# A change to a kernel

A Trainium2 kernel in Tile. Each change is traced through the code before it is run; then its result is given, and at the end why.

## The inputs

From the reference program:

~~~python
D_MODEL = 1024
BATCH = 1
SEQ = 128
DEPTH = 1
DEC_BATCH = 1
DEC_SEQ = 512
PAST_LEN = 128
GRID_W = 64
FFT_GROUPS = 4
FFT_GC = 128
FFT_W = FFT_GROUPS * FFT_GC
SGU_GROUPS = 4
SGU_GC = 128
SGU_W = SGU_GROUPS * SGU_GC
SGU_CHUNK = 128
GLA_H = 4
GLA_DK = 128
GLA_DV = 256
GLA_LR = 16
GLA_GATE_NORM = 16.0
GLA_CHUNK = 64
D_FF = 2816
N_BRANCH = 3
N_ADA = 6
LN_EPS = 1e-5
SPLITS = [FFT_W, SGU_W, SGU_W, GLA_H * GLA_DK, GLA_H * GLA_DK, GLA_H * GLA_DV, GLA_H * GLA_DV, 2 * GLA_LR, N_BRANCH * D_MODEL]
D_IN = sum(SPLITS)
kernel_name = "hybrid_fourier_sgu_gla_diffusion_step"
_first_inputs = setup_inputs
_narrow_inputs = setup_inputs
~~~

The reference program's inputs, by name, type and shape:

~~~text
x_prompt: float32 [1, 128, 1024]
x_sample: float32 [1, 512, 1024]
state_gla: float32 [1, 1, 2, 4, 128, 256]
c: float32 [1, 1024]
c_ctx: float32 [1024]
w_in: float32 [1, 1024, 7712]
b_merge: float32 [1, 3, 1024]
w_fft_out: float32 [1, 512, 1024]
sgu_g: float32 [1, 512]
sgu_ws: float32 [1, 4, 128, 128]
sgu_b: float32 [1, 4, 128]
w_sgu_out: float32 [1, 512, 1024]
gla_w2: float32 [1, 2, 16, 512]
gla_b: float32 [1, 2, 512]
gla_norm_g: float32 [1, 256]
w_gla_out: float32 [1, 1024, 1024]
w_o: float32 [1, 1024, 1024]
ln1_g: float32 [1, 1024]
ln1_b: float32 [1, 1024]
w_ada: float32 [1, 1024, 6144]
b_ada: float32 [1, 6144]
w_up: float32 [1, 1024, 5632]
w_dw: float32 [1, 3, 3, 2816]
b_dw: float32 [1, 2816]
w_down: float32 [1, 2816, 1024]
ln2_g: float32 [1, 1024]
ln2_b: float32 [1, 1024]
~~~

## The kernel

This version passes the check below. Parts that the changes do not touch are left out, as marked.

~~~python
import math
from contextlib import ExitStack
import numpy as np
import concourse.bass as bass
import concourse.tile as tile
from concourse import mybir
from concourse._compat import with_exitstack
F32 = mybir.dt.float32
F32R = mybir.dt.float32r
I32 = mybir.dt.int32
U32 = mybir.dt.uint32
AF = mybir.ActivationFunctionType
ALU = mybir.AluOpType
PSUM = bass.MemoryType.PSUM
P = 128
D = 1024
KT = D // P
TP = 128
TS = 512
T = TP + TS
NT = T // P
H = 4
DK = 128
DV = 256
LR = 16
CH = 64
DFF = 2816
NF = DFF // P
PARTS = [range(0, 6), range(6, 14), range(14, 22)]
N_CHUNKS = 152
VL = DV + 2 * LR
LAG = 12
AHEAD = 2
HOOK = 2, 7
FFT_FILL = 8, 2
MANUAL3 = {mybir.EngineType.PE, mybir.EngineType.DVE, mybir.EngineType.Activation}
GRID_W = 64
GRID_H = TS // GRID_W
NFQ = 258
EPS = 1e-5
ALPHA = 2.0 ** 0.25
MAGIC = float(0x5F3759DF - 0x400000 - 0x40000000)
HALVES = ((0, 320), (320, 320))
TILES = ((0, 384), (384, 256))
C_A, C_U, C_SV, C_Q, C_K, C_V, C_R, C_LR, C_GM = 0, 512, 1024, 1536, 2048, 2560, 3584, 4608, 4640
PB_ADA, PB_MERGE, PB_GLAB, PB_GNORM, PB_SGUG, PB_BDW, PB_WDW = 0, 32, 56, 64, 66, 70, 92
N_PAR = PB_WDW + 9 * NF
CI_ID, CI_MF, CI_MB, CI_SB, CI_S2 = 0, 128, 256, 384, 640
N_CST = CI_S2 + 2
# ... lines 50 to 83 left out
        for nh in range(2):
# ... lines 85 to 88 left out
def pack_params(w):
    def cols(v):
        v = v.reshape(-1)
        return v.reshape(v.size // P, P).T
    ba = w["b_ada"].reshape(6, D)
    gb = w["gla_b"].reshape(2, H, DK)
    return np.concatenate(
        [cols(ba[1]), cols(ba[0]), cols(ba[4]), cols(ba[3]), cols(w["b_merge"]), cols(gb),
         cols(w["gla_norm_g"]), cols(w["sgu_g"]), cols(w["b_dw"]), cols(w["w_dw"])],
        axis=1,
    )
# ... lines 100 to 103 left out
    same = (m // CH) == (l // CH)
# ... lines 105 to 123 left out
def layer_kernel(ctx, tc, wst, wada, par, cst, ftab, ttab, cond, x, state, sgub, wst_t, rows, bg, y, snew):
    nc = tc.nc
    V, A, PE = nc.vector, nc.scalar, nc.tensor
    plan = {}
    names = {"n": 0}
    def nm(s):
        names["n"] += 1
        return f"{s}_{names['n']}"
    cp = ctx.enter_context(tc.tile_pool(name="cp", bufs=1))
    strm = ctx.enter_context(tc.tile_pool(name="strm", bufs=2))
    hp = ctx.enter_context(tc.tile_pool(name="hp", bufs=16))
    gop = ctx.enter_context(tc.tile_pool(name="gop", bufs=16))
    mp = ctx.enter_context(tc.tile_pool(name="mp", bufs=8))
    pps = ctx.enter_context(tc.tile_pool(name="pps", bufs=2, space=PSUM))
    p1s = ctx.enter_context(tc.tile_pool(name="p1s", bufs=4, space=PSUM))
    def ppt(s="pp"):
        return pps.tile([P, 2, 512], F32, tag="pp", name=nm(s))
    def p1t(s="p1"):
        return p1s.tile([P, 512], F32, tag="p1", name=nm(s))
    def ht():
        return hp.tile([P, T], F32R, tag="h", name=nm("h"))
    def got(dt=F32R):
        return gop.tile([P, T], dt, tag="go", name=nm("go"))
    def mt():
        return mp.tile([P, T], F32, tag="m", name=nm("m"))
    def pv(pp):
        return pp[:, :, 0:320]
    def tv(t):
        return t.rearrange("p (a b) -> p a b", a=2)
    def low(out, src, hi):
        V.tensor_tensor(out, src, hi.bitcast(F32), op=ALU.subtract)
    def raw_chunk(src):
        r = strm.tile([P, 1024], F32, tag="raw", name=nm("raw"))
        nc.sync.dma_start(out=r, in_=src)
        return r
    def ada_chunk(pool, i):
        r = pool.tile([P, 4 * NFQ], F32, tag="rawa", bufs=2, name=nm("rawa"))
        nc.sync.dma_start(out=r[:, 0:1024], in_=wada[i])
        return r
    def raw_weights(*spec):
        i = plan.setdefault(spec, len(plan))
        return raw_chunk(wst[i])
    def chunk(*spec):
        return split(raw_weights(*spec))
    def split(r):
        wh = strm.tile([P, 1024], F32R, tag="wh", bufs=4, name=nm("wh"))
        wl = strm.tile([P, 1024], F32R, tag="wl", bufs=4, name=nm("wl"))
        A.copy(wh, r)
        low(wl, r, wh)
        return wh, wl
    def mm3(out, l, r, start, stop):
        PE.matmul(out, lhsT=l[0], rhs=r[0], start=start, stop=False)
        PE.matmul(out, lhsT=l[0], rhs=r[1], start=False, stop=False)
        PE.matmul(out, lhsT=l[1], rhs=r[0], start=False, stop=stop)
    def sl(pair, s):
        return pair[0][:, s], pair[1][:, s]
    def proj_cm(pp, w, acts, off=0):
        for _ in proj_steps(pp, w, acts, off):
            pass
    def proj_steps(pp, w, acts, off=0):
        n = len(acts)
        for o, (g0, gn) in zip((pp[:, 0], pp[:, 1]), HALVES):
            for k in range(n):
                mm3(o[:, 0:gn], sl(w, slice(off + k * P, off + (k + 1) * P)),
                    sl(acts[k], slice(g0, g0 + gn)), k == 0, k == n - 1)
                yield
    def proj_step(banks, w, acts, k):
        for o, (g0, gn) in zip(banks, HALVES):
            mm3(o[:, 0:gn], sl(w, slice(k * P, (k + 1) * P)), sl(acts[k], slice(g0, g0 + gn)),
                k == 0, k == KT - 1)
    def newton_steps(pool, var, n, pre, scale=1.0):
        hv = pool.tile([P, n], F32, tag=pre + "hv", name=nm(pre + "hv"))
        yy = pool.tile([P, n], F32, tag=pre + "y", name=nm(pre + "y"))
        tt = pool.tile([P, n], F32, tag=pre + "t", name=nm(pre + "t"))
# ... lines 198 to 213 left out
    def newton(pool, var, n, pre, scale=1.0):
        yy, steps = newton_steps(pool, var, n, pre, scale)
        for _ in steps:
            pass
        return yy
    def weave(*streams):
        streams = [iter(s_) for s_ in streams]
        while streams:
            for s_ in list(streams):
                try:
                    f = next(s_)
                except StopIteration:
                    streams.remove(s_)
                    continue
                if f is not None:
                    f()
    def stats(pool, src, pre):
        n = src.shape[1] // 512
        st = pool.tile([P, n, 6], F32, tag=pre + "st", name=nm(pre + "st"))
        mv = pool.tile([P, 2], F32, tag=pre + "mv", name=nm(pre + "mv"))
        for i in range(n):
            V.bn_stats(st[:, i, :], src[:, i * 512:(i + 1) * 512])
        V.bn_aggr(mv, st.rearrange("p a b -> p (a b)"))
        return mv[:, 0:1], newton(pool, mv[:, 1:2], 1, pre)
    def bc(ap, n):
        return ap.to_broadcast(list(ap.shape[:-1]) + [n])
    cs_t = cp.tile([P, N_CST], F32, name="cst")
    par_t = cp.tile([P, N_PAR], F32, name="par")
# ... lines 242 to 245 left out
    selb = cp.tile([P, 256], F32R, name="selb")
    half = cp.tile([P, 26], F32, name="half")
    mod = cp.tile([P, 2, KT, 4], F32, name="mod")
    csil = cp.tile([P, KT, 32], F32, name="csil")
    Tz = [cp.tile([P, P], F32, name=f"tz{i}") for i in range(2)]
    Uz = [cp.tile([P, P], F32, name=f"uz{i}") for i in range(2)]
    def pcol(base, i):
        return par_t[:, base + i:base + i + 1]
    def ada_cm(pool, which, j, raws, pa=None):
# ... lines 255 to 262 left out
        part = pool.tile([P, 256], F32, tag="adap", bufs=2, name=nm("adap"))
        A.copy(part, pa[:, 0:256])
        def spread():
            pb = pa[:, 256:260]
            for i in range(2):
                PE.matmul(pb[:, 2 * i:2 * i + 2], lhsT=part[:, i * P:(i + 1) * P], rhs=sel2,
                          start=True, stop=True)
            V.tensor_scalar(mod[:, which, j, 0:2], pb[:, 0:2], pcol(PB_ADA, 16 * which + j), 1.0,
                            op0=ALU.add, op1=ALU.add)
            V.tensor_scalar(mod[:, which, j, 2:4], pb[:, 2:4], pcol(PB_ADA, 16 * which + 8 + j), None,
                            op0=ALU.add)
        return spread
    def ada_row(pool, out, which, n0):
        pas, parts = {}, {}
        def step(g, nh, load):
            if g == 0:
                pas[nh] = p1t("adar")
            pa = pas[nh]
            for i, r in enumerate(load(n0 + nh * 4 + g)):
                PE.matmul(pa[32 * g:32 * g + 32, :], lhsT=csil[:, 2 * g + i, :], rhs=r,
                          start=(i == 0), stop=(i == 1))
        def take(nh):
            parts[nh] = pool.tile([P, 512], F32, tag="adar", bufs=2, name=nm("adar"))
            if nh:
                V.tensor_copy(parts[nh], pas[nh])
            else:
                A.copy(parts[nh], pas[nh])
        def finish(nh):
            part = parts[nh]
            brow = pool.tile([2, 512], F32, tag="brow", bufs=1, name=nm("brow"))
            nc.sync.dma_start(out=brow, in_=bg[which, nh * 512:(nh + 1) * 512].partition_broadcast(2))
            hi = pool.tile([P, 512], F32R, tag="adah", bufs=1, name=nm("adah"))
            lo = pool.tile([P, 512], F32R, tag="adal", bufs=1, name=nm("adal"))
            V.tensor_tensor(part[0:2, :], part[0:2, :], brow, op=ALU.add)
            A.copy(hi, part)
            low(lo, part, hi)
            for cd in range(2):
                pb = p1t("adab")
                PE.matmul(pb, lhsT=selb[:, cd * P:(cd + 1) * P], rhs=hi, start=True, stop=False)
                PE.matmul(pb, lhsT=selb[:, cd * P:(cd + 1) * P], rhs=lo, start=False, stop=True)
                A.copy(out[:, cd, nh * 512:(nh + 1) * 512], pb)
        return step, take, finish
    def ada_halves(r):
        return [r[:, i * 512:(i + 1) * 512] for i in range(2)]
    def ada_pair(i):
        pair = [mt()[:, 0:512] for _ in range(2)]
        for e, r in enumerate(pair):
            nc.sync.dma_start(out=r, in_=wada[i, :, e * 512:(e + 1) * 512])
        return pair
    def norm_stats(pool, a, sums, junk, pre):
        nmu = pool.tile([P, 1], F32, tag=pre + "nmu", name=nm(pre + "nmu"))
        ssq = pool.tile([P, 1], F32, tag=pre + "ssq", name=nm(pre + "ssq"))
        if len(sums) == 2:
            V.tensor_scalar(nmu, sums[0], sums[1], -1.0 / D, op0=ALU.add, op1=ALU.mult)
        else:
            V.tensor_scalar(nmu, sums[0], -1.0 / D, None, op0=ALU.mult)
        A.activation(junk, a, AF.Square, bias=nmu, accum_out=ssq)
        return nmu, newton(pool, ssq, 1, pre, 1.0 / D)
    def modulate(hi, tmp, src, which, k, cd, eng):
        sc = mod[:, which, k, cd:cd + 1]
        sh = mod[:, which, k, 2 + cd:3 + cd]
        A.activation(hi, src, AF.Identity, bias=sh, scale=sc)
        if eng is A:
            A.activation(tmp, src, AF.Identity, bias=sh, scale=sc)
        else:
            V.tensor_scalar(tmp, src, sc, sh, op0=ALU.mult, op1=ALU.add)
    A.preload_act_table_set("natural_log_exp_and_others")
    first = {}
    with tc.tile_pool(name="p0", bufs=1, reuse_waits="tile") as p0:
        xa = p0.tile([P, NT, D], F32, name="xa")
        cc = p0.tile([P, KT, 2], F32, name="cc")
        ce = p0.tile([P, KT, 2], F32, name="ce")
        zero = p0.tile([P, P], mybir.dt.bfloat16, name="zero")
        raws = {}
        def load_ada(k):
            for i in range(2):
                r = p0.tile([P, 1024], F32, tag="wa", bufs=6, name=nm("wa"))
                nc.sync.dma_start(out=r, in_=wada[2 * k + i])
                raws[k, i] = r
        def load_first(name, spec):
            r = raw_weights(*spec)
            wh = strm.tile([P, 1024], F32R, tag="wh", bufs=4, name=nm("wh"))
            wl = strm.tile([P, 1024], F32R, tag="wl", bufs=4, name=nm("wl"))
            first[name] = wh, wl
            fill[name] = r
# ... lines 348 to 370 left out
        def col(tag, n=1):
            return p0.tile([P, n], F32, name=nm(tag))
        def fill_h(name):
            A.copy(first[name][0], fill[name])
        def fill_l(name):
            low(first[name][1], fill[name], first[name][0])
        def turn_x(t):
            pp = ppt("xT")
            flat = pp.rearrange("p a b -> p (a b)")
            for k in range(KT):
                PE.transpose(flat[:, k * P:(k + 1) * P], xa[:, t, k * P:(k + 1) * P], ident)
            return flat
        def turn_halves(t):
            out = [p1t("xT"), p1t("xT")]
            for k in range(KT):
                PE.transpose(out[k // 4][:, (k % 4) * P:(k % 4 + 1) * P], xa[:, t, k * P:(k + 1) * P], ident)
            return out
        def warm(o, n):
            for _ in range(n):
                PE.matmul(o[:, 0:P], lhsT=zero, rhs=zero, start=True, stop=True)
        def make_h(k):
            tmp = p0.tile([P, T], F32, tag="htmp", bufs=2, name=nm("htmp"))
            hi, lo = ht(), ht()
            c = slice(k * P, (k + 1) * P)
            modulate(hi[:, 0:TP], tmp[:, 0:TP], xa[:, 0, c], 0, k, 0, V)
            v4 = lambda a: a[:, TP:].rearrange("p (t n) -> p t n", n=P)
            modulate(v4(hi), v4(tmp), xa[:, 1:NT, c], 0, k, 1, V)
            low(lo, tmp, hi)
            h.append((hi, lo))
        def bn(t):
            st = p0.tile([P, 2, 6], F32, name=nm("st"))
            mv = col("mv", 2)
            ops = [lambda i=i: V.bn_stats(st[:, i, :], xa[:, t, i * 512:(i + 1) * 512]) for i in range(2)]
            return mv, ops + [lambda: V.bn_aggr(mv, st.rearrange("p a b -> p (a b)"))]
        def sums(t):
            s_ = col("sum")
            junk = p0.tile([P, D], mybir.dt.bfloat16, tag="junk", bufs=1, name=nm("junk"))
            A.activation(junk, xa[:, t, :], AF.Identity, accum_out=s_)
            return s_, col("nmu"), col("var")
        def squares(t, s_, nmu, var):
            V.tensor_scalar(nmu, s_, -1.0 / (32 * D), None, op0=ALU.mult)
            junk = p0.tile([P, D], mybir.dt.bfloat16, tag="junk", bufs=1, name=nm("junk"))
            A.activation(junk, xa[:, t, :], AF.Square, bias=nmu, scale=1.0 / 32, accum_out=var)
        def apply_v(t, mu, rs):
            V.tensor_scalar(xa[:, t, :], xa[:, t, :], mu, rs, op0=ALU.subtract, op1=ALU.mult)
        def apply_a(t, nmu, rs):
            V.tensor_scalar(nmu, nmu, 32.0, rs, op0=ALU.mult, op1=ALU.mult)
            A.activation(xa[:, t, :], xa[:, t, :], AF.Identity, bias=nmu, scale=rs)
        ada = lambda k: ada_cm(p0, 0, k, [raws[k, i] for i in range(2)])
        with tc.manual_schedule(engines=MANUAL3):
# ... lines 421 to 429 left out
            mv0, ops = bn(0)
            weave(ops)
            r0, st = newton_steps(p0, mv0[:, 1:2], 1, "s0")
            weave(st, [lambda: V.tensor_scalar(ce, ce, 1.0, None, op0=ALU.add), lambda: V.reciprocal(ce, ce),
                       lambda: V.tensor_tensor(csil[:, :, 0:2], cc, ce, op=ALU.mult), None, None, None,
                       lambda: squares(1, *s1)])
# ... lines 436 to 438 left out
            mv2, ops = bn(2)
            weave(ops)
            r1, st1 = newton_steps(p0, s1[2], 1, "s1")
            r2, st2 = newton_steps(p0, mv2[:, 1:2], 1, "s2")
            mv4, ops = bn(4)
            weave(st1, st2, [None, lambda: squares(3, *s3)] + ops)
            apply_a(1, s1[1], r1)
            A.copy(xa[:, 0, :], t0)
            warm(wm, 72)
            r3, st3 = newton_steps(p0, s3[2], 1, "s3")
            r4, st4 = newton_steps(p0, mv4[:, 1:2], 1, "s4")
            weave([lambda: apply_v(2, mv2[:, 0:1], r2)], st3, st4)
            t2 = turn_halves(2)
            t1 = turn_x(1)
# ... lines 453 to 472 left out
            def v_step(k):
                w, c = first[f"vl{k // 3}"], k % 3 * VL
                for t in range(NT):
                    mm3(vb[t][:, 0:VL], sl(h[k], slice(t * P, (t + 1) * P)), sl(w, slice(c, c + VL)),
                        k == 0, k == KT - 1)
            def q_step(k):
                proj_step((qb[:, 0], qb[:, 1]), first["q"], h, k)
            def refill(name):
                fill_h(name)
                fill_l(name)
# ... lines 483 to 516 left out
    def more(n):
        while n and fill:
            try:
                next(fill[0])
                n -= 1
            except StopIteration:
                fill.pop(0)
    def run(g):
        for _ in g:
            pass
    def gate_steps(branch, j, pool=None):
        w = chunk("cm", "w_in", C_GM + branch * D + j * P)
        pp = ppt("gm")
        yield from proj_steps(pp, w, h)
        g = pool.tile([P, T], F32, tag="gate", bufs=3, name=nm("gate")) if pool else mt()
        A.activation(tv(g), pv(pp), AF.Tanh, bias=half[:, branch * 8 + j:branch * 8 + j + 1], scale=0.5)
        opened[branch, j] = g
    def gate(pool, branch, j):
        if (branch, j) not in opened:
            run(gate_steps(branch, j, pool))
        return opened.pop((branch, j))
    oT = []
    with tc.tile_pool(name="pg", bufs=1, reuse_waits="tile") as pg:
        def tmp_t():
            return pg.tile([P, T], F32, tag="tmp", bufs=3, name=nm("tmp"))
        def c10(t):
            return t.rearrange("p (c l) -> p c l", l=CH)
        def c5(t):
            return t.rearrange("p (s c l) -> p s c l", c=2, l=CH)
# ... lines 546 to 576 left out
        def gates(hd, dirs=range(2)):
            for d in dirs:
                run(gate_chain(hd, d))
        def scaled(hd, which, banks):
            s_, store = ((DK ** -0.5, qs), (1.0, ks))[which]
            dst = pg.tile([P, T], F32, tag="qk"[which], bufs=2, name=nm("qk"))
            store[hd] = dst
            if isinstance(banks, tuple):
                for o, (g0, gn) in zip(banks, HALVES):
                    A.mul(dst[:, g0:g0 + gn], o[:, 0:gn], s_)
            else:
                A.mul(tv(dst), pv(banks), s_)
        def proj_qk(hd, which, w=None):
            if w is None:
                w = chunk("cm", "w_in", (C_Q, C_K)[which] + hd * DK)
            pp = ppt("qkp")
            yield from proj_steps(pp, w, h)
            scaled(hd, which, pp)
        def keep_v(t, o, copy):
            vt = pg.tile([P, DV], F32, tag=f"v{t}", bufs=2, name=nm("v"))
            copy(vt, o)
            return vt
# ... lines 599 to 613 left out
        def proj_r(hd, i):
            w = early.pop(("r", hd, i), None) or chunk("cm", "w_in", C_R + hd * DV + i * P)
            pp = ppt("rp")
            yield from proj_steps(pp, w, h)
            sr = pg.tile([P, T], F32, tag="silr", bufs=2, name=nm("silr"))
            A.activation(tv(sr), pv(pp), AF.Tanh, scale=0.5)
            V.scalar_tensor_tensor(tv(sr), tv(sr), 1.0, pv(pp), op0=ALU.add, op1=ALU.mult)
            sils[hd, i] = sr
        def prepare_steps(hd):
            q, k = qs.pop(hd), ks.pop(hd)
            qx = pg.tile([P, NT, 6, CH], F32, tag="qx", name=nm("qx"))
# ... lines 625 to 627 left out
            for d in range(2):
                last = c10(g_[d])[:, :, CH - 1:CH] if d == 0 else c10(g_[d])[:, :, 0:1]
                dl.append(tmp_t())
                de.append(pg.tile([P, 2 * NT, 1], F32, tag="dec", bufs=4, name=nm("dec")))
# ... lines 632 to 644 left out
            for d in range(2):
                d2 = pg.tile([P, NT, 1], F32, tag="dec2", bufs=4, name=nm("dec2"))
# ... lines 647 to 661 left out
        def prepare(hd):
            run(prepare_steps(hd))
        os2 = {}
        def attend(hd, hooks=()):
# ... lines 666 to 668 left out
            S = [{}, {}]
            for d in range(2):
                s0 = pg.tile([P, DV], F32, tag=f"S{d}{1 if d == 0 else 4}", name=nm("S"))
# ... lines 672 to 674 left out
            def turn(s):
                p1 = p1t("kdTp")
                for d in range(2):
                    PE.transpose(p1[:, d * P:(d + 1) * P], kds[d][:, s * P:(s + 1) * P], ident)
                kdT[s] = pg.tile([P, 256], F32, tag="kdT", bufs=4, name=nm("kdT"))
                A.copy(kdT[s], p1[:, 0:256])
            def advance(d, s):
                p1 = p1t("dS")
                PE.matmul(p1[:, 0:DV], lhsT=kdT[s][:, d * P:(d + 1) * P], rhs=v[s], start=True, stop=True)
                if s == 0:
                    so = pg.tile([P, DV], F32, tag="jk", bufs=1, name=nm("so"))
                    A.copy(so, p1[:, 0:DV])
                    nc.sync.dma_start(out=snew[d, hd], in_=so)
                else:
                    n = s + 1 if d == 0 else s - 1
                    sn = pg.tile([P, DV], F32, tag=f"S{d}{n}", name=nm("S"))
                    V.scalar_tensor_tensor(sn, S[d][s], dec2[d][:, s], p1[:, 0:DV], op0=ALU.mult, op1=ALU.add)
                    S[d][n] = sn
            ats = {}
            def scores(s):
# ... lines 695 to 704 left out
                at = pg.tile([P, P], F32, tag="at", bufs=2, name=nm("at"))
                V.tensor_tensor(at, tz, uz, op=ALU.add)
                ats[s] = at
            ms = pg.tile([P, NT], F32, tag="ms", bufs=2, name=nm("ms"))
            os_ = {}
            def output(s):
                po = p1t("op")
                PE.matmul(po[:, 0:DV], lhsT=ats[s], rhs=v[s], start=True, stop=(s == 0))
                if s:
                    PE.matmul(po[:, 0:DV], lhsT=qx[:, s, 0:2, :], rhs=S[0][s], start=False, stop=False)
                    PE.matmul(po[:, 0:DV], lhsT=qx[:, s, 4:6, :], rhs=S[1][s], start=False, stop=True)
                ot = pg.tile([P, DV], F32, tag=f"o{s}", name=nm("o"))
                V.tensor_copy(ot, po[:, 0:DV])
                jk = pg.tile([P, DV], F32, tag="jk", bufs=1, name=nm("jk"))
                A.activation(jk, po[:, 0:DV], AF.Square, scale=1.0 / 16, accum_out=ms[:, s:s + 1])
                os_[s] = ot
            def go(*ops):
                for f, *a_ in ops:
                    f(*a_)
                more(1)
                hooks["n"] = hooks.get("n", 0) + 1
                if hooks["n"] in hooks:
                    gates(*hooks[hooks["n"]])
                    more(1)
# ... lines 729 to 834 left out
    def merge(g, pp, j):
        if len(m) <= j:
            m.append(g)
            V.scalar_tensor_tensor(tv(g), tv(g), 1.0, pv(pp), op0=ALU.add, op1=ALU.mult)
        else:
            V.scalar_tensor_tensor(tv(g), tv(g), 1.0, pv(pp), op0=ALU.add, op1=ALU.mult)
            V.tensor_tensor(m[j], m[j], g, op=ALU.add)
    with tc.tile_pool(name="pf", bufs=1, reuse_waits="tile") as pf:
# ... lines 843 to 848 left out
        ft = pf.tile([P, 512], F32, name="ftab")
        nc.sync.dma_start(out=ft, in_=ftab)
        csh = pf.tile([P, 256], F32R, name="csh")
        csl = pf.tile([P, 256], F32R, name="csl")
# ... lines 853 to 855 left out
        for i in range(2):
            r = pf.tile([P, 4 * NFQ], F32, tag="rawa", bufs=2, name=nm("ttr"))
            nc.sync.dma_start(out=r, in_=ttab[i])
            a = pf.tile([P, 4 * NFQ], F32R, name=f"tth{i}")
            b = pf.tile([P, 4 * NFQ], F32R, name=f"ttl{i}")
# ... lines 861 to 866 left out
        def mix_in(g):
            w = chunk("cm", "w_in", C_A + g * P)
            pp = ppt("fa")
            yield from proj_steps(pp, w, h)
            ah = pf.tile([P, T], F32R, tag="ah", bufs=1, name=nm("ah"))
            al = pf.tile([P, T], F32R, tag="al", bufs=1, name=nm("al"))
            A.copy(tv(ah), pv(pp))
            low(tv(al), pv(pp), tv(ah))
            mixed[g] = ah, al
        def channel_dft(g):
            pq = {}
            for t in (1, 2, 3, 4, 0):
# ... lines 879 to 882 left out
                if t == 0:
                    pr = pf.tile([P, 256], F32, tag="pq0", bufs=1, name=nm("pq0"))
                    A.copy(pr, p1[:, 0:256])
                    pq[t] = pr
                else:
                    ph = pf.tile([P, 256], F32R, tag=f"pqh{t}", bufs=1, name=nm("pqh"))
                    pl = pf.tile([P, 256], F32R, tag=f"pql{t}", bufs=1, name=nm("pql"))
# ... lines 890 to 893 left out
        def token_dft(pq):
            aft = pf.tile([P, T], F32, tag="aft", bufs=1, name=nm("aft"))
# ... lines 896 to 907 left out
            us = pf.tile([P, NFQ], F32, tag="us", bufs=1, name=nm("us"))
# ... lines 909 to 927 left out
        w2_ = None
        for j in range(KT):
            ada_cm(pf, 1, j, [ada_chunk(pf, 16 + 2 * j + i) for i in range(2)])()
            g = gate(pf, 0, j)
            if j % 2 == 0:
                w2_ = chunk("cm2", "w_fft_out", j * P)
            pp = ppt()
            proj_cm(pp, w2_, af, off=(j % 2) * 512)
            merge(g, pp, j)
    wo = {}
    def wide(*spec):
        r = raw_weights(*spec)
        out = []
        for nh in range(2):
            c = r[:, nh * 512:(nh + 1) * 512]
            hi, lo = got()[:, 0:512], got()[:, 0:512]
            A.copy(hi, c)
            low(lo, c, hi)
            out.append((hi, lo))
        return out
    def halves(w):
        return [sl(w, slice(i * 512, (i + 1) * 512)) for i in range(2)]
    def wo_wide(kk):
        wo[kk] = wide("tm", "w_o", 0, 1024, kk)
    def wo_chunk(kk):
        wo[kk] = halves(chunk("tm", "w_o", 0, 1024, kk))
    late = ctx.enter_context(tc.tile_pool(name="late", bufs=1, reuse_waits="tile"))
    g1 = late.tile([P, 2, D], F32, tag="g12", name="g1")
    ada_step, ada_take, ada_finish = ada_row(late, g1, 0, 32)
    with tc.tile_pool(name="psg", bufs=1, reuse_waits="tile") as pq_:
        wsT = pq_.tile([P, 4, P], F32, name="wsT")
        nc.sync.dma_start(out=wsT, in_=wst_t)
        sb_bc = pq_.tile([P, 4, P], F32, name="sbbc")
        nc.sync.dma_start(out=sb_bc, in_=sgub.partition_broadcast(P))
        wv = [chunk("tm", "w_in", C_SV, 512, 2 * g) for g in range(4)]
        vn = []
        for t in range(NT):
            p1 = p1t()
            for kk in range(KT):
                c0 = (kk % 2) * 512
                mm3(p1, sl(h[kk], slice(t * P, (t + 1) * P)), sl(wv[kk // 2], slice(c0, c0 + 512)),
                    kk == 0, kk == KT - 1)
            vt = pq_.tile([P, 512], F32, tag=f"sv{t}", name=nm("sv"))
            A.activation(vt, p1, AF.Gelu_apprx_tanh)
            mu, rs = stats(pq_, vt, "sg")
            V.tensor_scalar(vt, vt, mu, rs, op0=ALU.subtract, op1=ALU.mult)
            vn.append(vt)
        pr = []
        for g in range(4):
            w = chunk("cm", "w_in", C_U + g * P)
            pp = ppt()
            proj_cm(pp, w, h)
            u = pq_.tile([P, T], F32, tag="u", bufs=2, name=nm("u"))
            A.activation(tv(u), pv(pp), AF.Gelu_apprx_tanh)
            pm = ppt()
            flat = pm.rearrange("p a b -> p (a b)")
            for t in range(NT):
                PE.matmul(flat[:, t * P:(t + 1) * P], lhsT=vn[t][:, g * P:(g + 1) * P], rhs=wsT[:, g, :],
                          start=True, stop=True)
            vm = pq_.tile([P, T], F32, tag="vm", bufs=2, name=nm("vm"))
            sb = sb_bc[:, g:g + 1, :].to_broadcast([P, NT, P])
            V.scalar_tensor_tensor(vm.rearrange("p (n q) -> p n q", q=P),
                                   flat[:, 0:T].rearrange("p (n q) -> p n q", q=P),
                                   pcol(PB_SGUG, g), sb, op0=ALU.mult, op1=ALU.add)
            V.tensor_tensor(u, u, vm, op=ALU.mult)
            hi, lo = got(), got()
            A.copy(hi, u)
            low(lo, u, hi)
            pr.append((hi, lo))
        for j in range(KT):
            ada_step(j % 4, j // 4, lambda i: ada_halves(ada_chunk(pq_, i)))
            if j % 4 == 3:
                ada_take(j // 4)
                ada_finish(j // 4)
            g = gate(pq_, 1, j)
            if j % 2 == 0:
                w2_ = chunk("cm2", "w_sgu_out", j * P)
            pp = ppt()
            proj_cm(pp, w2_, pr, off=(j % 2) * 512)
            merge(g, pp, j)
            if j >= 5 and j < 7:
                wo_wide(j - 5)
    mm_ = []
    for j in range(KT):
        hi, lo = ht(), ht()
        A.mul(hi, m[j], 0.5)
        V.scalar_tensor_tensor(lo, m[j], 0.5, hi.bitcast(F32), op0=ALU.mult, op1=ALU.subtract)
        mm_.append((hi, lo))
    accp = ctx.enter_context(tc.tile_pool(name="acc", bufs=1, reuse_waits="tile"))
    acc = [accp.tile([P, D], F32, name=f"acc{t}") for t in range(NT)]
    h2 = []
    xn = {}
    up = {}
    landed = {}
    with tc.tile_pool(name="pl", bufs=1, reuse_waits="tile") as pl:
        lng = pl.tile([P, D], F32, name="lng")
        lnb = pl.tile([P, D], F32, name="lnb")
        nc.sync.dma_start(out=lng, in_=rows[0].partition_broadcast(P))
        nc.sync.dma_start(out=lnb, in_=rows[1].partition_broadcast(P))
        pso = {}
        def mix(t, order, part=range(KT)):
            if part[0] == 0:
                pp = ppt("wo")
                pso[t] = [pp[:, 0], pp[:, 1]]
            for n in part:
                kk = order[n]
                for nh in range(2):
                    mm3(pso[t][nh], sl(mm_[kk], slice(t * P, (t + 1) * P)), wo[kk][nh], n == 0, n == KT - 1)
        sums = {}
        def evac(t, part=range(2)):
            cd = 0 if t == 0 else 1
            if part[0] == 0:
                xt = pl.tile([P, D], F32, tag="xr", bufs=2, name=nm("xr"))
                nc.sync.dma_start(out=xt, in_=x[t * P:(t + 1) * P, :])
                sums[t] = pl.tile([P, 3], F32, tag="sums", bufs=3, name=nm("sums")), xt
            sm_, xt = sums[t]
            a = acc[t]
            for nh in part:
                c = slice(nh * 512, (nh + 1) * 512)
                V.tensor_tensor(a[:, c], pso[t][nh], g1[:, cd, c], op=ALU.mult)
                V.scalar_tensor_tensor(a[:, c], xt[:, c], ALPHA, a[:, c], op0=ALU.mult, op1=ALU.add,
                                       accum_out=sm_[:, nh:nh + 1])
        def norm(t):
            a = acc[t]
            sm_, xt = sums[t]
            nm2 = pl.tile([P, 1], F32, tag="nm2", bufs=2, name=nm("nm2"))
            for pre in ("s1", "s2"):
                nmu = pl.tile([P, 1], F32, tag=pre + "nmu", bufs=2, name=nm(pre + "nmu"))
                ssq = pl.tile([P, 1], F32, tag=pre + "ssq", bufs=2, name=nm(pre + "ssq"))
                if pre == "s1":
                    V.tensor_scalar(nmu, sm_[:, 0:1], sm_[:, 1:2], -1.0 / D, op0=ALU.add, op1=ALU.mult)
                else:
                    V.tensor_scalar(nmu, sm_[:, 2:3], -1.0 / D, None, op0=ALU.mult)
                yield
                A.activation(xt, a, AF.Square, bias=nmu, accum_out=ssq)
                if pre == "s1":
                    V.scalar_tensor_tensor(a, a, nmu, lng, op0=ALU.add, op1=ALU.mult)
                yield
                rs, steps = newton_steps(pl, ssq, 1, pre + str(t % 2), 1.0 / D)
                yield from steps
                if pre == "s1":
                    V.scalar_tensor_tensor(a, a, rs, lnb, op0=ALU.mult, op1=ALU.add, accum_out=sm_[:, 2:3])
                    yield
            V.tensor_tensor(nm2, nmu, rs, op=ALU.mult)
            yield
            xn[t] = [mt(), mt()] if t < 3 else [xt[:, 0:512], xt[:, 512:]]
            for nh in range(2):
                if nh == 0 or t < 3:
                    A.activation(xn[t][nh][:, 0:512], a[:, nh * 512:(nh + 1) * 512], AF.Identity, bias=nm2, scale=rs)
                else:
                    V.tensor_scalar(xn[t][nh][:, 0:512], a[:, nh * 512:(nh + 1) * 512], nmu, rs,
                                    op0=ALU.add, op1=ALU.mult)
        def turn_xn(t0, t1, ks):
            n = (t1 - t0) * P
            p1 = p1t("xT2")
            for i, k in enumerate(ks):
                for t in range(t0, t1):
                    PE.transpose(p1[:, i * n + (t - t0) * P:i * n + (t - t0 + 1) * P],
                                 xn[t][k // 4][:, (k % 4) * P:(k % 4 + 1) * P], ident)
            return {k: p1[:, i * n:(i + 1) * n] for i, k in enumerate(ks)}
        def channel(t0, t1, k, src, eng):
            n = (t1 - t0) * P
            c = slice(t0 * P, t1 * P)
            if k == len(h2):
                h2.append((got(), got()))
            tmp = pl.tile([P, 256], F32, tag="htmp", bufs=4, name=nm("htmp"))
            hi, lo = h2[k]
            modulate(hi[:, c], tmp[:, 0:n], src[k], 1, k, 0 if t0 == 0 else 1, eng)
            low(lo[:, c], tmp[:, 0:n], hi[:, c])
        def open_up(j, i):
            if j == 2:
                r = raw_weights("cm", "w_up", i * DFF + j * P)
                w = []
                for e in range(2):
                    hi, lo = ht(), ht()
                    A.copy(hi[:, 0:512], r[:, e * 512:(e + 1) * 512])
                    low(lo[:, 0:512], r[:, e * 512:(e + 1) * 512], hi[:, 0:512])
                    w += [sl((hi, lo), slice(n * P, (n + 1) * P)) for n in range(4)]
                up[j, i] = w, []
                return
            w = chunk("cm", "w_up", i * DFF + j * P)
            if j == 0:
                pp = ppt("up")
                up[j, i] = w, [pp[:, 0], pp[:, 1]]
            else:
                up[j, i] = w, [p1t("up")]
        def land(j, i, gi):
            if (j, i) not in landed:
                landed[j, i] = mt()
            g0, gn = TILES[gi]
            A.copy(landed[j, i][:, g0:g0 + gn], up[j, i][1][gi][:, 0:gn])
        def first_up(gi, i, ks=range(KT), js=range(2)):
            g0, gn = TILES[gi]
            for k in ks:
                for j in js:
                    w, o = up[j, i]
                    if gi == len(o):
                        o.append(p1t("up"))
                    mm3(o[gi][:, 0:gn], w[k] if j == 2 else sl(w, slice(k * P, (k + 1) * P)),
                        sl(h2[k], slice(g0, g0 + gn)), k == 0, k == KT - 1)
        for kk in range(4, KT):
            wo_chunk(kk)
        for kk in range(2, 4):
            wo_wide(kk)
        for t in range(NT - 1):
            mix(t, [0, 1, 4, 5, 6, 7, 2, 3])
            if t < 3:
                evac(t)
                weave(norm(t))
        order = [4, 5, 6, 7, 0, 1, 2, 3]
        t0 = lambda k, e: channel(0, 1, k, x0, e)
        t1 = lambda k, e: channel(1, 3, k, x1, e)
        def tick(n):
            for _ in range(n):
                for g in list(back):
                    if next(g, back) is back:
                        back.remove(g)
        with tc.manual_schedule(engines=MANUAL3):
            mix(4, order, range(0, 6))
            evac(3)
            for j in range(2):
                open_up(j, 0)
            x0 = turn_xn(0, 1, range(4))
            x1 = turn_xn(1, 3, (0, 1))
            x1.update(turn_xn(1, 3, (2, 3)))
            mix(4, order, range(6, KT))
            for k in range(4):
                t0(k, A)
                t1(k, V)
            first_up(0, 0, range(0, 1))
            x0 = turn_xn(0, 1, range(4, KT))
            first_up(0, 0, range(1, 2))
            x1 = turn_xn(1, 3, (4, 5))
            first_up(0, 0, range(2, 3))
            x1.update(turn_xn(1, 3, (6, 7)))
            evac(4, (0,))
            for k in (4, 5):
                t0(k, A)
                t1(k, V)
            open_up(0, 1)
            for k in (6, 7):
                t0(k, A)
                t1(k, V)
            first_up(0, 0, range(3, KT))
            evac(4, (1,))
            open_up(1, 1)
            land(1, 0, 0)
            g2 = late.tile([P, 2, D], F32, tag="g12", name="g2")
            ada_step, ada_take, ada_finish = ada_row(late, g2, 1, 40)
            first_up(0, 1)
            back = [norm(3), norm(4)]
            tick(2)
            open_up(2, 0)
            for g in range(4):
                ada_step(g, 0, ada_pair)
            first_up(0, 0, range(KT), (2,))
            tick(9)
            open_up(2, 1)
            land(1, 1, 0)
            ada_take(0)
            first_up(0, 1, range(KT), (2,))
            tick(3)
            land(2, 0, 0)
            tick(99)
            def last_channels(k):
                x3 = turn_xn(3, 5, (k, k + 1))
                for e in range(2):
                    channel(3, 5, k + e, x3, V if e else A)
            for k in range(0, KT, 2):
                last_channels(k)
                if k == 2:
                    land(2, 1, 0)
            for g in range(4):
                ada_step(g, 1, ada_pair)
            first_up(1, 0, range(KT), (0,))
            first_up(1, 1, range(KT), (0,))
            ada_take(1)
            for j in (1, 2):
                for i in range(2):
                    first_up(1, i, range(KT), (j,))
        for j in range(3):
            for i in range(2):
                land(j, i, 1)
                if j == 0:
                    land(j, i, 0)
        for nh in range(2):
            ada_finish(nh)
    with tc.tile_pool(name="pu", bufs=1, reuse_waits="tile") as pu:
        lng = pu.tile([P, D], F32, name="lng2")
        lnb = pu.tile([P, D], F32, name="lnb2")
        nc.sync.dma_start(out=lng, in_=rows[2].partition_broadcast(P))
        nc.sync.dma_start(out=lnb, in_=rows[3].partition_broadcast(P))
        def expand(j):
            at = []
            for i in range(2):
                if (j, i) in landed:
                    a = landed.pop((j, i))
                else:
                    a = mt()
                    w = chunk("cm", "w_up", i * DFF + j * P)
                    pp = ppt("up")
                    proj_cm(pp, w, h2)
                    A.copy(tv(a), pv(pp))
                at.append(a)
            a, gt = at
            cv = mt()
            def tap(r, c):
                return pcol(PB_WDW, (r * 3 + c) * NF + j)
            V.tensor_scalar(cv, a, tap(1, 1), pcol(PB_BDW, j), op0=ALU.mult, op1=ALU.add)
            for c, (o0, o1, i0) in ((0, (1, TP, 0)), (2, (0, TP - 1, 1))):
                V.scalar_tensor_tensor(cv[:, o0:o1], a[:, i0:i0 + o1 - o0], tap(1, c), cv[:, o0:o1],
                                       op0=ALU.mult, op1=ALU.add)
            ag = a[:, TP:].rearrange("p (r c) -> p r c", c=GRID_W)
            cg = cv[:, TP:].rearrange("p (r c) -> p r c", c=GRID_W)
            for r in range(3):
                for c in range(3):
                    if r == 1 and c == 1:
                        continue
                    r0, r1 = max(0, 1 - r), GRID_H - max(0, r - 1)
                    c0, c1 = max(0, 1 - c), GRID_W - max(0, c - 1)
                    V.scalar_tensor_tensor(cg[:, r0:r1, c0:c1],
                                           ag[:, r0 + r - 1:r1 + r - 1, c0 + c - 1:c1 + c - 1],
                                           tap(r, c), cg[:, r0:r1, c0:c1], op0=ALU.mult, op1=ALU.add)
            A.activation(cv, cv, AF.Gelu_apprx_tanh)
            V.tensor_tensor(cv, cv, gt, op=ALU.mult)
            hi, lo = ht(), ht()
            A.copy(hi, cv)
            low(lo, cv, hi)
            return hi, lo
        def contract(pr, ws, t, c0, cn, first, accum=None):
            cd = 0 if t == 0 else 1
            p1 = p1t("dn")
            n = len(pr)
            o = c0 % 512
            for i in range(n):
                mm3(p1[:, 0:cn], sl(pr[i], slice(t * P, (t + 1) * P)), sl(ws[i // 2][i % 2], slice(o, o + cn)),
                    i == 0, i == n - 1)
            c = slice(c0, c0 + cn)
            ftmp = pu.tile([P, 512], F32, tag="ftmp", bufs=2, name=nm("ftmp"))
            V.tensor_tensor(ftmp[:, 0:cn], p1[:, 0:cn], g2[:, cd, c], op=ALU.mult)
            if accum is None:
                V.scalar_tensor_tensor(acc[t][:, c], acc[t][:, c], ALPHA if first else 1.0, ftmp[:, 0:cn],
                                       op0=ALU.mult, op1=ALU.add)
            else:
                V.scalar_tensor_tensor(acc[t][:, c], ftmp[:, 0:cn], 1.0, acc[t][:, c], op0=ALU.mult, op1=ALU.add,
                                       accum_out=accum)
        for part in PARTS[:-1]:
            pr = []
            for j in part:
                pr.append(expand(j))
            for nh in range(2):
                ws = [halves(chunk("tm", "w_down", nh * 512, 512, j)) for j in part[::2]]
                for t in range(NT):
                    contract(pr, ws, t, nh * 512, 512, part is PARTS[0])
        part = PARTS[-1]
        pr = [expand(j) for j in part]
        ws = [[halves(chunk("tm", "w_down", 0, 512, j)) for j in part[::2]],
              [wide("tm", "w_down", 512, 512, j) for j in part[::2]]]
        sums, stat = {}, {}
        def finish(t, nmu, steps):
            a = acc[t]
            halves_ = [slice(i * 512, (i + 1) * 512) for i in range(2)]
            rs, st = steps
            weave(st, [None, None] + [
                lambda c=c: V.scalar_tensor_tensor(a[:, c], a[:, c], nmu, lng[:, c], op0=ALU.add, op1=ALU.mult)
                for c in halves_])
            for c in halves_:
                V.scalar_tensor_tensor(a[:, c], a[:, c], rs, lnb[:, c], op0=ALU.mult, op1=ALU.add)
                nc.sync.dma_start(out=y[t * P:(t + 1) * P, c], in_=a[:, c])
        def last_down(t, nh):
            if t < NT - 1:
                if nh == 0:
                    sums[t] = pu.tile([P, 2], F32, tag="sums", bufs=NT, name=nm("sums"))
                sm_ = sums[t]
                contract(pr, ws[nh], t, nh * 512, 512, False, sm_[:, nh:nh + 1])
                if nh == 0:
                    return
                junk = pu.tile([P, D], mybir.dt.bfloat16, tag="junk", bufs=1, name=nm("junk"))
                nmu = pu.tile([P, 1], F32, tag="nmu", bufs=2, name=nm("nmu"))
                ssq = pu.tile([P, 1], F32, tag="ssq", bufs=2, name=nm("ssq"))
                V.tensor_scalar(nmu, sm_[:, 0:1], sm_[:, 1:2], -1.0 / D, op0=ALU.add, op1=ALU.mult)
                A.activation(junk, acc[t], AF.Square, bias=nmu, accum_out=ssq)
                finish(t, nmu, newton_steps(pu, ssq, 1, "s3", 1.0 / D))
                return
            if nh == 0:
                stat["st"] = pu.tile([P, 4, 6], F32, name="st4")
            st = stat["st"]
            for i in range(2):
                c0 = nh * 512 + i * 256
                contract(pr, ws[nh], t, c0, 256, False)
                V.bn_stats(st[:, 2 * nh + i, :], acc[t][:, c0:c0 + 256])
            if nh:
                mv = pu.tile([P, 2], F32, name="mv4")
                nmu = pu.tile([P, 1], F32, tag="nmu", bufs=2, name=nm("nmu"))
                V.bn_aggr(mv, st.rearrange("p a b -> p (a b)"))
                V.tensor_scalar(nmu, mv[:, 0:1], -1.0, None, op0=ALU.mult)
                finish(t, nmu, newton_steps(pu, mv[:, 1:2], 1, "s3"))
        for t, nh in [(0, 0), (1, 0), (0, 1), (1, 1)] + [(t, nh) for t in range(2, NT) for nh in range(2)]:
            last_down(t, nh)
    assert len(plan) == N_CHUNKS
    return list(plan)
def kernel(**inputs):
    import concourse.bacc as _bacc
    from concourse.bass_utils import run_bass_kernel_spmd as _run
    a = {k: np.asarray(v) for k, v in inputs.items()}
    w = {k: v[0] for k, v in a.items() if k not in ("x_prompt", "x_sample", "state_gla", "c", "c_ctx")}
    cst, ftab, ttab = const_tables()
    cond = np.stack([a["c_ctx"], a["c"][0]], axis=-1).reshape(KT, P, 2).transpose(1, 0, 2)
    ba = w["b_ada"].reshape(6, D)
    ins = {
        "wst": np.zeros((N_CHUNKS, P, 1024), np.float32),
        "wada": pack_ada(w["w_ada"]),
        "par": pack_params(w),
        "cst": cst,
        "ftab": ftab,
        "ttab": ttab,
        "cond": cond,
        "x": np.concatenate([a["x_prompt"][0], a["x_sample"][0]], axis=0),
        "state": a["state_gla"][0, 0],
        "sgub": w["sgu_b"],
        "wst_t": w["sgu_ws"].transpose(2, 0, 1),
        "rows": np.stack([w["ln1_g"], w["ln1_b"], w["ln2_g"], w["ln2_b"]]),
        "bg": np.stack([ba[2], ba[5]]),
    }
    nc = _bacc.Bacc("TRN2", target_bir_lowering=False, num_devices=1)
    arrays, args = {}, []
    for name, v in ins.items():
        v = np.ascontiguousarray(v)
        arrays[f"in_{name}"] = v
        args.append(nc.dram_tensor(f"in_{name}", v.shape, mybir.dt.from_np(v.dtype), kind="ExternalInput").ap())
    args.append(nc.dram_tensor("out_y", (T, D), F32, kind="ExternalOutput").ap())
    args.append(nc.dram_tensor("out_s", (2, H, DK, DV), F32, kind="ExternalOutput").ap())
    with tile.TileContext(nc) as tc:
        plan = layer_kernel(tc, *args)
    arrays["in_wst"] = pack_weights(w, plan)
    r = _run(nc, [arrays], core_ids=[0]).results[0]
    y = r["out_y"]
    return y[:TP][None], y[TP:][None], r["out_s"][None, None]
~~~

## The check

Each version is built for the chip and then run in the instruction-level simulator with its race detector on. The run must end, and the outputs must be finite and agree with the reference within bounds. A version can fail by a data race, a semaphore race, a deadlock, NaN or inf, wrong values, a read of memory that it has not written, or a refusal by the build. The simulator fills memory that was never written with NaN and refuses most reads of bytes that still belong to an earlier tile. Tile gives a tile its slot at its first write; tiles of one tag take their slots in the order in which the code first writes them, while other ready work may be reordered; a deadlock over slots is found when the kernel is built. The race detector takes semaphore waits and drains, with what follows from them, as order. Queue order serves between TensorE's matmuls and transposes, except in the row-tile case below; on another engine it does not order a compute instruction's write after an earlier compute instruction's read, whatever the distance. It also counts as data races, when nothing orders them, two engines on one PSUM bank and 32-partition quadrant, reads included; two matmuls from different row tiles of one tiling mode into one bank and quadrant; and two Pool instructions in which different Q7 cores both read or both write the same 16 partitions, the cores being counted from each operand's start partition. A wait on an engine's compute instruction covers its earlier compute instructions. Most reads of SBUF or PSUM bytes last written under another tensor's name are refused, padding included.

## Change 1, to the kernel above

~~~diff
--- before.py
+++ after.py
@@ -1125,15 +1125,25 @@
                         o.append(p1t("up"))
                     mm3(o[gi][:, 0:gn], w[k] if j == 2 else sl(w, slice(k * P, (k + 1) * P)),
                         sl(h2[k], slice(g0, g0 + gn)), k == 0, k == KT - 1)
+        g2 = late.tile([P, 2, D], F32, tag="g12", name="g2")
+        ada_step, ada_take, ada_finish = ada_row(late, g2, 1, 40)
         for kk in range(4, KT):
             wo_chunk(kk)
         for kk in range(2, 4):
             wo_wide(kk)
         for t in range(NT - 1):
             mix(t, [0, 1, 4, 5, 6, 7, 2, 3])
+            if t < 2:
+                for g in range(4):
+                    ada_step(g, t, ada_pair)
+                ada_take(t)
             if t < 3:
                 evac(t)
-                weave(norm(t))
+                if t:
+                    ada_finish(t - 1)
+                    weave(norm(t - 1))
+            if t == 2:
+                weave(norm(2))
         order = [4, 5, 6, 7, 0, 1, 2, 3]
         t0 = lambda k, e: channel(0, 1, k, x0, e)
         t1 = lambda k, e: channel(1, 3, k, x1, e)
@@ -1172,19 +1182,14 @@
             evac(4, (1,))
             open_up(1, 1)
             land(1, 0, 0)
-            g2 = late.tile([P, 2, D], F32, tag="g12", name="g2")
-            ada_step, ada_take, ada_finish = ada_row(late, g2, 1, 40)
             first_up(0, 1)
             back = [norm(3), norm(4)]
             tick(2)
             open_up(2, 0)
-            for g in range(4):
-                ada_step(g, 0, ada_pair)
             first_up(0, 0, range(KT), (2,))
             tick(9)
             open_up(2, 1)
             land(1, 1, 0)
-            ada_take(0)
             first_up(0, 1, range(KT), (2,))
             tick(3)
             land(2, 0, 0)
@@ -1197,11 +1202,8 @@
                 last_channels(k)
                 if k == 2:
                     land(2, 1, 0)
-            for g in range(4):
-                ada_step(g, 1, ada_pair)
             first_up(1, 0, range(KT), (0,))
             first_up(1, 1, range(KT), (0,))
-            ada_take(1)
             for j in (1, 2):
                 for i in range(2):
                     first_up(1, i, range(KT), (j,))
@@ -1210,8 +1212,6 @@
                 land(j, i, 1)
                 if j == 0:
                     land(j, i, 0)
-        for nh in range(2):
-            ada_finish(nh)
     with tc.tile_pool(name="pu", bufs=1, reuse_waits="tile") as pu:
         lng = pu.tile([P, D], F32, name="lng2")
         lnb = pu.tile([P, D], F32, name="lnb2")
~~~

### Trace

1. The diff, hunk by hunk.
   - Hunk 1a: `g2 = late.tile(... tag="g12")` and `ada_row(late, g2, 1, 40)` move up, ahead of `wo_chunk`/`wo_wide`. They touch tag `g12` in `late` (bufs=1), shared with `g1`.
   - Hunk 1b: in the `mix` loop, t = 0 and 1 run four `ada_step(g, t, ada_pair)` and `ada_take(t)`. Tags: `m` (8 slots), `p1` (4 PSUM slots), `adar` (2).
   - Hunk 1c: `ada_finish(0)` at t=1 and `ada_finish(1)` at t=2, after `evac(t)`; `norm(t)` moves one trip later, and `norm(2)` runs at t=2. Tags: `brow`, `adah`, `adal`, `p1`, and writes of `g2`.
   - Hunks 2 and 3: the old `g2`, `ada_step` and `ada_take` are removed from the manual block.
   - Hunk 4: the two `ada_finish(nh)` after that block are removed.

2. Names. `evac` reads `g1`, which is not rebound; `ada_step, ada_take, ada_finish` are rebound after the last use of the old trio in the `psg` pool. `contract` reads `g2`, still defined. Nothing is left unbound.

3. `ada_step` in the loop. For t=0, `pas[0] = p1t("adar")` takes one bank; four row groups write partitions 0-31, 32-63, 64-95, 96-127, two matmuls each, so all 128 partitions and 512 columns are written. Wada chunks are `n0 + nh*4 + g`, 40..43 and then 44..47, the same as before. These matmuls read 32 `csil` columns per group, as in the removed calls. `ada_take(0)` copies the bank on ScalarE and `ada_take(1)` on VectorE; each bank is released afterwards. Four matmul groups in one bank go to different column groups, not to different row tiles. This place closes.

4. `m` slots. Could 16 `ada_pair` tiles starve? At that point the eight `m[j]` tiles were last read in the `mm_` loop, so they release; each `ada_pair` tile releases once its matmul has read it. `norm(0)`'s two `xn[0]` tiles are first written after all 16 in code order, then `xn[1]` and `xn[2]`: 6 held of 8. No stall comes from here.

5. `xr` with 2 slots. Order: xt0 (evac 0), xt1 (evac 1), `norm(0)` uses xt0, xt2 (evac 2), then `norm(1)`, `norm(2)`. xt2 waits for `norm(0)`, which comes earlier in code and has its inputs (`sm_` of evac 0, `lng`, `lnb`). `sums` has 3 slots and `nm2` 2. The delay of `norm` by one trip closes.

6. Tag `g12`. Question: when can `g2` get its slot? The pool has bufs=1 and the tag does not override it, so `g1` and `g2` share one slot of 2*1024*4 = 8192 bytes per partition. The first write of `g2` is in `ada_finish(0)`, cd=0: `A.copy(out[:, cd, nh * 512:(nh + 1) * 512], pb)`. It has to wait for the release of `g1`, which waits on all accessors of `g1`. The reads are in `evac`: `V.tensor_tensor(a[:, c], pso[t][nh], g1[:, cd, c], op=ALU.mult)`, called for t=0,1,2 in the loop, `evac(3)` in the manual block, and `evac(4, (0,))` and `evac(4, (1,))` there too. The last is well after `ada_finish(0)` in the code. In the old code `ada_finish` stood after `evac(4, (1,))`, so the wait was satisfied by earlier work. Now it reaches forward. Whether that alone is fatal depends on what the waiting copies hold.

7. What they hold. In `ada_finish(0)`, cd=0 and cd=1 each take `pb = p1t("adab")`, and `ada_finish(1)` takes two more. Each pb has one reader, the `A.copy` into `g2`. Every one of these copies needs the `g2` slot. The matmuls writing pb need only `hi`, `lo`, `selb`: for nh=0 these come from `parts[0]`; for nh=1, `adah` (bufs=1) frees once the nh=0 matmuls have read it. So all four pb tiles can be written, and they then hold 4 of 4 `p1` slots until the copies run. `pps` adds no slot for them, being another pool with its own tag.

8. The next `p1` users in code order. The manual block, on PE, VectorE and ScalarE, runs `mix(4, order, range(0, 6))`, `evac(3)`, `open_up` for j=0 and 1 (with `up[1, 0]` only asked for, not written), then `x0 = turn_xn(0, 1, range(4))`. That calls `p1t("xT2")` and its first write is a `PE.transpose`. Tiles of one tag are first written in code order, so this fifth `p1` tile comes after the four pb tiles and needs one of them released.

9. Does `g1` become free without that transpose? The remaining reads of `g1` are `evac(3)` and `evac(4)`. `evac(3)` needs `mix(3)`, in `pp` slots, and can run. `evac(4, (0,))` needs bank 0 of `pso[4]` finished, whose last step is n=7 in `mix(4, order, range(6, KT))`. In the written PE order of the manual block this comes after `x0 = turn_xn(0, 1, range(4))`, `x1 = turn_xn(1, 3, (0, 1))` and `(2, 3)`. On VectorE, `evac(4, (0,))` also stands behind `t1(k, V)`, whose source `x1` is one of those transposes.

10. The cycle: the transpose waits for a `p1` slot; the slot waits for `A.copy` into `g2`; the copy waits for `g1`'s release; the release waits for `evac(4)`; `evac(4)` waits for `mix(4, ..., range(6, KT))` and the channel work; those stand behind the transpose in the manual order. If instead the ScalarE copies are placed ahead of the manual block's ScalarE work, a loop closes too: on VectorE `evac(4, (0,))` stands behind `low` in `open_up`, which needs an `A.copy` that stands behind them. Could the scheduler leave the pb matmuls till later? Their `p1` first writes precede xT2's in code order, so the transpose cannot go first.

11. Other places. The removed `ada_finish` calls took no wait that another read relied on: `contract` reads `g2` by tile dependency. SBUF use does not grow, since `adar`, `brow`, `adah`, `adal` already existed in `late`. The bodies of `newton_steps` are partly left out and do not bear on the cycle.

12. Weighing. Arithmetic, chunk indices, `m`, `xr` and `sums` slots all hold. The single slot of `g12`, with four pb banks held by copies awaiting it, closes a loop on each order considered, and a slot deadlock is met at the build, before any value is computed. The forecast is a deadlock.

Verdict before the run: it deadlocks (chance of passing: 4 in 100).

### Result

The version deadlocked.

~~~text
DeadlockException: Deadlock detected!
Tile g2_6975 (needed by I-7196, InstTensorCopy from kernel.py::303) is waiting for a slot of tag 'g12' of pool 'late' (bufs=1); all of that tag's slots are held by g1_5616.
Tile raw_1227_7748 (needed by I-7749, InstDMACopy from kernel.py::157) is waiting for a slot of tag 'raw' of pool 'strm' (bufs=2); all of that tag's slots are held by raw_1204_7620, raw_1216_7679.
Tile xT2_1172_7495 (needed by I-7496, InstMatmult from kernel.py::1085) is waiting for a slot of tag 'p1' of pool 'p1s' (bufs=4); all of that tag's slots are held by adab_1111_7193, adab_1112_7197, adab_1132_7302, adab_1133_7306.
If the tiles on a line above must be live at the same time, raise bufs= for their tag or give some of them another tag.
  line 1360, in kernel: with tile.TileContext(nc) as tc:
~~~

## Trying a fix

Step 6 found the fault and steps 7 to 10 its loop: `g2_6975` waits for `g12` behind `g1_5616`, and four `adab` tiles withhold `p1` from `xT2_1172_7495`. The `ada_finish(t - 1)` line is at fault. It must follow `evac(4, (1,))`; a second `g12` slot costs 8192 bytes.

~~~diff
--- before.py
+++ after.py
@@ -1141,5 +1141,4 @@
                 evac(t)
                 if t:
-                    ada_finish(t - 1)
                     weave(norm(t - 1))
             if t == 2:
@@ -1213,4 +1212,6 @@
                 if j == 0:
                     land(j, i, 0)
+        for nh in range(2):
+            ada_finish(nh)
     with tc.tile_pool(name="pu", bufs=1, reuse_waits="tile") as pu:
         lng = pu.tile([P, D], F32, name="lng2")
~~~

The first write of `g2` again follows every read of `g1`, so no `adab` bank waits on later code. The early steps and takes stay. `parts[0]` and `parts[1]` fill the two `adar` slots until the finishes, with no other user between. The new risk is a loop hidden so far among the early `m` tiles, the delayed norms or the `raw` line of the message; the counts of `m`, `xr` and `sums` hold, so a pass is likely. Chance of passing: 87 in 100.

The patched version passed the check.

The run confirms that the build orders the patched version and that its values hold; it was not run on a chip. The patch cures the fault for the check. It gives up the early `ada_finish` calls: the bias add, the split and the copies into `g2` come after the manual block again. The early `ada_step` and `ada_take` and the delayed `norm` passed together; no run tested either alone.

## Why change 1 failed

A tile takes its slot at its first write, and in a tag with `bufs=1` that write waits for every access of the previous tile. The first half of the rule comes from the check's text on slots; the message shows the wait, with `g1_5616` holding the tag's only slot. Before the change, both `ada_finish` calls stood after `evac(4, (1,))`, the last read of `g1`, so the copies into `g2` waited only on earlier code. The `raw` line is likely a follower of the same stall.

On a chip. The build stops while the instructions are being ordered, so no program exists and nothing reaches a chip.

The trace in hindsight. The forecast was right. Step 6 listed the readers of `g1` up to `evac(4, (1,))`, step 7 counted the `adab` tiles against the `p1` slots, and steps 8 to 10 closed the loop. The trace did not foresee the `raw` wait, and the cycle does not need it.

One count in step 3 is wrong: each matmul of `ada_step` reads 32 `csil` columns, so a group's two matmuls read 64; nothing in the forecast rests on it. Step 10 weighed two orders without choosing; the message shows both the copy and the transpose waiting. Step 11 set aside the left-out lines of `newton_steps`, and the cycle did not rest on them. The early `ada_step`, `ada_take` and delayed `norm` that steps 3 to 5 cleared remain in the patched version, which passed.

To carry over. When a tile's first write is moved earlier and all slots of its tag may still be held, list every access, now later in the code, of the tile whose slot it must take, and count which slots of other tags the waiting write's inputs hold that those accesses need.
